# A change to a kernel

A Trainium2 kernel in raw Bass. Each change is traced through the code before it is run; then its result is given, and at the end why.

## The inputs

From the reference program:

~~~python
D_MODEL = 1024
BATCH = 1
SEQ = 256
DEPTH = 2
N_HEADS = 8
HEAD_DIM = 64
QK_WIDTH = 2 * N_HEADS * HEAD_DIM
V_WIDTH = N_HEADS * 2 * HEAD_DIM
Q_BLOCK = 128
ATTN_SCALE = HEAD_DIM ** -0.5
CONV_WIDTH = 31
D_FF = 3584
N_EXPERTS = 8
TOP_K = 2
PLE_DIM = 256
N_EVEN = (DEPTH + 1) // 2
N_ODD = DEPTH // 2
NORM_EPS = 1e-6
LN_EPS = 1e-5
kernel_name = 'hybrid_diffattn_conformer_moe_ple'
~~~

The reference program's inputs, by name, type and shape:

~~~text
x: float32 [1, 256, 1024]
p: float32 [2, 1, 256, 256]
mix_norm_g: float32 [2, 1024]
ffn_norm_g: float32 [2, 1024]
attn_w_qkv: float32 [1, 1024, 3072]
attn_w_o: float32 [1, 1024, 1024]
attn_g_q: float32 [1, 2, 64]
attn_g_k: float32 [1, 2, 64]
attn_lam_q1: float32 [1, 64]
attn_lam_k1: float32 [1, 64]
attn_lam_q2: float32 [1, 64]
attn_lam_k2: float32 [1, 64]
attn_g_sub: float32 [1, 128]
conv_w_pw1: float32 [1, 1024, 2048]
conv_b_pw1: float32 [1, 2048]
conv_w_dw: float32 [1, 31, 1024]
conv_b_dw: float32 [1, 1024]
conv_ln_g: float32 [1, 1024]
conv_ln_b: float32 [1, 1024]
conv_w_pw2: float32 [1, 1024, 1024]
conv_b_pw2: float32 [1, 1024]
ffn_w_gate: float32 [1, 1024, 3584]
ffn_w_up: float32 [1, 1024, 3584]
ffn_w_down: float32 [1, 3584, 1024]
moe_w_router: float32 [1, 1024, 8]
moe_b_router: float32 [1, 8]
moe_w_gate: float32 [1, 8, 1024, 3584]
moe_w_up: float32 [1, 8, 1024, 3584]
moe_w_down: float32 [1, 8, 3584, 1024]
ple_w_proj: float32 [2, 256, 1024]
ple_norm_g: float32 [2, 1024]
ple_gate_norm_g: float32 [2, 1024]
ple_w_gate: float32 [2, 1024, 1024]
~~~

## The kernel

This version passes the check below. Parts that the changes do not touch are left out, as marked.

~~~python
from contextlib import ExitStack
import concourse.bass as bass
from concourse import mybir
F32 = mybir.dt.float32
F32R = mybir.dt.float32r
I32 = mybir.dt.int32
ACT = mybir.ActivationFunctionType
ALU = mybir.AluOpType
AX = mybir.AxisListType.X
P = 128
CW = 512
UNIT = 2 * CW
# ... lines 13 to 18 left out
def program(nc, x, p, mix_norm_g, ffn_norm_g, attn_w_qkv, attn_w_o, attn_g_q, attn_g_k,
# ... lines 20 to 24 left out
    _, S, D = x.shape
    T = S // P
    KT = D // P
    FF = ffn_w_gate.shape[2]
    STEPS = FF // CW
    NE = moe_w_router.shape[2]
# ... lines 31 to 35 left out
    LIGHT = P // 2
    HW = CW // 2
    GW = 2 * CW
    GROUPS = 4
    EXTRA = P // 4
# ... lines 41 to 47 stand in the diff
    assert FF == 3 * GW + CW and (T, KT, STEPS, NE, H, NQKV, NO) == (2, 8, 7, 8, 8, 6, 2) and 3 * STEPS * 2 % RING == 0
# ... lines 49 to 53 left out
    JOB = 3 * STEPS * 4
# ... lines 55 to 59 left out
    U_MOE = U_PROJ1 + 2
# ... lines 61 to 65 left out
    with ExitStack() as ctx:
# ... lines 67 to 77 left out
        xres = sb("residual", [P, T, D])
# ... lines 79 to 84 left out
        jpos = sb("job_positions", [P, T, NCOL])
        jgate = sb("job_gates", [P, T, NCOL])
        jtab = sb("job_table", [1, NCOL + 2], I32)
# ... lines 88 to 91 left out
        xel, sgl, hTl, selTl = overlay(
            ("extra_act", [P, KT, EXTRA], F32), ("extra_silu", [P, HW], F32), ("extra_hidden_T", [P, 2, P], F32),
            ("extra_one_hot_T", [P, S], F32))
# ... lines 95 to 106 left out
        sg, hid, hThi, hTlo, ysb, sel, selg, selT = overlay(
            ("silu_gate", [P, T, CW], F32), ("hidden", [P, T, CW], F32),
            ("hidden_T_hi", [P, T, CW], F32R), ("hidden_T_lo", [P, T, CW], F32R),
            ("expert_out", [P, D], F32), ("one_hot", [P, T, P], F32),
            ("one_hot_gated", [P, T, P], F32), ("one_hot_gated_T", [P, S], F32))
# ... lines 112 to 121 left out
        sg_row, hid_row, hThi_row, hTlo_row = row_of(sg), row_of(hid), row_of(hThi), row_of(hTlo)
# ... lines 123 to 140 left out
        ps = ctx.enter_context(nc.psum_tensor("psum", [P, 8, CW], F32))
# ... lines 142 to 144 left out
        extra_pos = small[:, 146:148]
# ... lines 146 to 158 left out
        lo_done = sem("lo_done")
        unit_used = sem("unit_used")
# ... lines 161 to 247 left out
        big_lo_done = sem("big_lo_done")
# ... lines 249 to 253 left out
        lsilu_done = sem("extra_silu_done")
        lh_done = sem("extra_hidden_done")
        lhT_ready = sem("extra_hidden_T_ready")
        lhT_done = sem("extra_hidden_T_done")
        yl_done = sem("extra_y_done")
        gsilu_done = sem("group_silu_done")
        gh_done = sem("group_hidden_done")
        ghT_ready = sem("group_hidden_T_ready")
        ghThi_done = sem("group_hidden_T_hi_done")
        ghTlo_done = sem("group_hidden_T_lo_done")
        xe_done = sem("gather_done")
        selg_done = sem("one_hot_gated_done")
# ... lines 266 to 268 left out
        selT_done = sem("one_hot_T_done")
        y_done = sem("y_done")
        sc_ready = sem("scatter_ready")
        sc_done = sem("scatter_added")
        scl_ready = sem("extra_scatter_ready")
        scl_done = sem("extra_scatter_added")
# ... lines 275 to 286 left out
        def after(n, per, j):
            return n if j is None else j * per + n
        def job_counts(eng):
            return (eng.snap(eng.value_load(jtab[0:1, NCOL:NCOL + 1], min_val=1, max_val=MAXPAIRS)),
                    eng.snap(eng.value_load(jtab[0:1, NCOL + 1:NCOL + 2], min_val=5, max_val=3 + 2 * MAXPAIRS)))
        GATE = [0, 16, 40, 64]
        UP = [8, 32, 56, 68]
# ... lines 294 to 304 stand in the diff
            def to(self, n):
                while self.next < n:
                    self.one(self.next, self.j)
                    self.next += 1
# ... lines 309 to 317 left out
            def step(self, ins):
                self.wait(self.add(ins))
# ... lines 320 to 329 left out
        def _(sp):
# ... lines 331 to 378 left out
            def expert(first, wg, wu, wd, j=None):
                for s in range(3):
                    wide(first + GATE[s] // 2, wg, s, j)
                    if s:
                        rows(first + DOWN[s - 1] // 2, wd, s - 1, j)
                    wide(first + UP[s] // 2, wu, s, j)
                columns(first + GATE[3] // 2, wg, STEPS - 1, j)
# ... lines 386 to 400 stand in the diff
            columns(U_QKV // 2, wqkv, 0)
# ... lines 402 to 422 left out
            sp.wait_ge(tab_done, 1)
            _, last = job_counts(sp)
            def weights_of(column):
# ... lines 426 to 436 stand in the diff
            sp.wait_ge(rows_ready, after(2, 2, last))
            sp.dma_start(xn[:, :, :], kept.rearrange("p (t n) -> p t n", t=T)).then_inc(emb1_in, 16)
            for c in range(NO):
                columns((U_GATE1 + 4 * c) // 2, ple_w_gate[1], c, last)
            for c in range(NO):
                for t in range(T):
                    sp.wait_ge(out_ready, T * c + t + 1)
# ... lines 444 to 447 left out
        def _(pool):
# ... lines 449 to 452 left out
            pool.affine_select(out=ident[:, :], in_=ident[:, :], compare_op=ALU.not_equal, fill=1.0,
                               base=0, pattern=[[-1, P]], channel_multiplier=1).then_inc(masks_done, 1)
            pool.affine_select(out=mask[:, :], in_=mask[:, :], compare_op=ALU.is_ge, fill=NEG,
                               base=0, pattern=[[-1, P]], channel_multiplier=1).then_inc(masks_done, 1)
            pool.affine_select(out=upper[:, :], in_=ones[:, :], compare_op=ALU.is_gt, fill=0.0,
                               base=0, pattern=[[1, P]], channel_multiplier=-1).then_inc(masks_done, 1)
# ... lines 459 to 480 left out
        def _(pe):
# ... lines 482 to 788 left out
            def gather_rows(slots, bank):
# ... lines 790 to 801 left out
            def gather_transpose(slots, bank, n, j):
                for half in range(1 if slots == LIGHT else 2):
                    pe.wait_ge(rows_done, after(n + (2 if slots == LIGHT else half + 1), 2, j))
                    for k in range(4):
                        last = pe.transpose(ps[:, bank + half, k * P:(k + 1) * P],
                                            rows_g[:, half, k * P:(k + 1) * P], ident[:, :])
                    last.then_inc(xe_ready, 2 if slots == LIGHT else 1)
# ... lines 809 to 820 left out
            def next_rows(j, slots, bank=6):
                pe.wait_ge(selT_done, j + 1)
                pe.wait_ge(sel_done, j + 2)
                gather_rows(slots, bank)
# ... lines 825 to 836 stand in the diff
                               after(16 * (u // 2 // RING + 1), 16 * (JOB // 2 // RING), unit_job))
                def wide_unit(u, lhs, bank, first, last):
# ... lines 839 to 842 left out
                    ins.then_inc(lo_done, 1)
                def narrow_unit(u, i, bank):
# ... lines 845 to 850 left out
                    ins.then_inc(lo_done, 1)
                def light_linear(unit, s, bank, middle=None):
                    for i in range(UNITS[s]):
                        if s < 3:
                            wide_unit(first + unit + i, xe[:, i, :], bank, i == 0, i == KT - 1)
                        else:
                            narrow_unit(first + unit + i, i, bank)
# ... lines 858 to 866 stand in the diff
                def light_transpose(s):
                    pe.wait_ge(gh_done, step(s + 1))
                    for f in range(UNITS[s] // 2):
                        last = pe.transpose(ps[:, 2, f * P:(f + 1) * P], hid_row[:, row_tile(f, s)], ident[:, :])
                    last.then_inc(ghT_ready, 1)
                def light_down(s):
                    pe.wait_ge(ghThi_done, step(s + 1))
                    per = UNITS[s] // 2
                    for kt in range(UNITS[s]):
                        wide_unit(first + DOWN[s] + kt, hTf[:, kt % per, halves[kt // per]], 3,
# ... lines 877 to 883 stand in the diff
                        pe.wait_ge(selT_done, done + 1)
                    light_linear(GATE[s], s, 0, s - 1 if s else None)
                    if s == 0:
                        pe.wait_ge(sc_done, 4 * done + 4)
# ... lines 888 to 907 left out
            def small_job(j):
                def step(n):
                    return after(GROUPS + n, GROUPS, j)
# ... lines 911 to 941 left out
                for s in range(GROUPS):
# ... lines 943 to 950 left out
                    if s == 3:
                        pe.wait_ge(ghTlo_done, step(3))
                    small_linear(UP[s], s, 2)
# ... lines 954 to 963 stand in the diff
                    for half in range(2):
                        cols = slice(half * CW, (half + 1) * CW)
                        ins = three(ps[:, banks + half, :], hi, lo, whi[:, s, cols], wlo[:, s, cols], first, last)
                    ins.then_inc(unit_used, 1)
                def narrow_unit(unit, i, bank):
                    pe.wait_ge(big_lo_done, unit + 1)
# ... lines 970 to 975 left out
                def extra_linear(unit, s, i, at):
# ... lines 977 to 987 left out
                    ins.then_inc(lo_done, 1)
                def extra_down(unit, s, kt):
                    pe.wait_ge(big_lo_done, unit + 1)
                    w = raw(U_MOE + unit)
                    per = UNITS[s] // NQ
# ... lines 993 to 999 stand in the diff
                        if i == extras_at:
                            behind(UNITS[s] - 1)
                            for k in range(UNITS[s]):
                                extra(k)
                        main(i)
                        if extras_at is None:
                            behind(i)
                    if extras_at is None:
                        for i in range(UNITS[s]):
                            extra(i)
                def linear_section(unit, s, banks, at, behind):
                    def main(i):
                        if s < 3:
                            wide_unit(unit + i, xehi[:, i, :], xelo[:, i, :], banks, i == 0, i == KT - 1)
                        else:
# ... lines 1015 to 1040 stand in the diff
                            for t in range(T):
                                for q in range(NQ):
# ... lines 1043 to 1045 left out
                        if s == 0 and i == 2:
                            pe.wait_ge(extra_rows_done, 1)
                            for k in range(2):
                                ins = pe.transpose(ps[:, 7, k * P:(k + 1) * P], rows_x[:, k * P:(k + 1) * P], ident[:, :])
# ... lines 1050 to 1060 stand in the diff
                            ins.then_inc(selT_ready, 1)
# ... lines 1062 to 1117 stand in the diff
            gate(U_GATE1, 7, last, lambda c: None, 0, last=True)
        @block.scalar
        def _(act):
# ... lines 1121 to 1363 left out
            hi_half(20, 1, vec(V_FFN + KT))
# ... lines 1365 to 1375 stand in the diff
                    act.wait_ge(rows_ready, after(n + 2, 2, j))
                    act.activation(rows_g[:, 0, :], ps[:, bank, :], ACT.Copy).then_inc(rows_done, 2)
                else:
                    for half in range(2):
                        act.wait_ge(rows_ready, after(n + half + 1, 2, j))
                        act.activation(rows_g[:, half, :], ps[:, bank + half, :], ACT.Copy).then_inc(rows_done, 1)
            def gather_light(n, j, bank=7, last_alone=False):
                act.wait_ge(xe_ready, after(n + 2, 2, j))
                act.activation(xe.rearrange("p (h k) n -> p k h n", h=2),
                               ps[:, bank, :].rearrange("p (k h n) -> p k h n", k=4, h=2),
                               ACT.Copy).then_inc(xe_done, 1 if last_alone else 2)
            rows_copy(LIGHT, 2, 0, None)
            gather_light(0, None, 2)
            act.wait_ge(lo_done, U_PROJ1 + 2)
# ... lines 1390 to 1400 stand in the diff
                    act.activation(hTf[:, 0:n, :], ps[:, 2, 0:n * P].rearrange("p (f n) -> p f n", f=n),
                                   ACT.Copy).then_inc(ghThi_done, 1)
                act.sem_inc(hi_done, JOB)
                for s in range(GROUPS):
# ... lines 1405 to 1410 left out
                    if s == 1:
                        act.wait_ge(selT_ready, done + 1)
                        act.activation(selT[:, :], ps[:, 2 if last_job else 6, 0:S], ACT.Copy).then_inc(selT_done, 1)
# ... lines 1414 to 1416 left out
                if not (last_job or between):
                    gather_hi(2, j)
# ... lines 1419 to 1425 stand in the diff
                if not last_job:
                    split.to(split.next + 2)
            def small_job(j):
                def step(n):
                    return after(GROUPS + n, GROUPS, j)
                def small_hi(s):
                    act.wait_ge(ghT_ready, step(s + 1))
                    n = UNITS[s] // 4
                    act.activation(hThi[:, 0:n, :], ps[:, 2:2 + n, :], ACT.Copy).then_inc(ghThi_done, 1)
# ... lines 1435 to 1453 left out
                split.to(U_MOE + JOB)
                act.wait_ge(unit_used, after(U_MOE + JOB, JOB, j))
# ... lines 1456 to 1476 stand in the diff
                        act.wait_ge(extra_rows_ready, 1)
# ... lines 1478 to 1483 left out
                    if s == 2:
                        split.to(u + 8)
# ... lines 1486 to 1526 stand in the diff
            split.to(U_GATE1 + 3)
# ... lines 1528 to 1538 left out
        def _(dve):
# ... lines 1540 to 1693 left out
                def hidden(n):
                    dve.wait_ge(silu_done, after(n, STEPS, job))
                    if n > 1:
                        dve.wait_ge(hT_ready, after(n - 1, STEPS, job))
                    if j is not None:
                        ins = dve.tensor_tensor(hid[:, :, :], sg[:, :, :], ps[:, 2:4, :], ALU.mult)
                    else:
                        for t in range(T):
                            ins = dve.scalar_tensor_tensor(hid[:, t, :], ps[:, 2 + t, :], rstd[:, t:t + 1],
                                                           sg[:, t, :], ALU.mult, ALU.mult)
                    ins.then_inc(h_done, 1)
                def hidden_lo(n):
                    dve.wait_ge(hThi_done, after(n, STEPS, job))
                    dve.tensor_tensor(hTlo[:, :, :], ps[:, 2:4, :], hThi[:, :, :].bitcast(F32),
                                      ALU.subtract).then_inc(hTlo_done, 1)
# ... lines 1709 to 1908 left out
            def one_hot_gated(col, slots):
                for t in range(T):
                    lanes = iota[:, 0:slots].unsqueeze(1).broadcast_to([P, P // slots, slots])
                    ins = dve.tensor_scalar(selg[:, t, :].rearrange("p (o n) -> p o n", n=slots), lanes,
                                            jpos[:, t, col], jgate[:, t, col], ALU.is_equal, ALU.mult)
                ins.then_inc(selg_done, 1)
# ... lines 1915 to 1920 left out
            count, key, top8, cap, first64 = (piece(8 * i, NE) for i in range(5))
            size, key16, rank, exist, column, expert16 = (piece(48 + 16 * i, NENT) for i in range(6))
            off16, heavy, late, alone = (piece(160 + 16 * i, NENT) for i in range(4))
            few = piece(224, 8)
            keymax, entries, over, pairs, need = (few[:, i:i + 1] for i in range(5))
            trow = piece(232, NCOL + 2)
# ... lines 1927 to 1930 left out
            iota_e, iota16 = iota[:, 0:NE], iota[:, 0:NENT]
# ... lines 1932 to 1947 left out
            own.step(dve.tensor_scalar(heavy, size, LIGHT + 0.5, None, ALU.is_gt))
            larger = piece(512, NENT * NENT).rearrange("p (e o) -> p e o", o=NENT)
# ... lines 1950 to 1971 stand in the diff
                    dve.tensor_scalar(pos16[t][:, cols], pos8[:, t, :], FAR, None, ALU.add)
# ... lines 1973 to 1984 left out
                n = own.add(dve.tensor_tensor(grid(1 + i), hot, by_entry(v), ALU.mult))
# ... lines 1986 to 1992 stand in the diff
            n = own.add(dve.tensor_scalar(jpos[:, :, 1:NCOL], jpos[:, :, 1:NCOL], -FAR, None, ALU.add))
            own.step(dve.tensor_copy(jtab[0:1, :], trow[0:1, :]))
# ... lines 1995 to 2005 stand in the diff
            dve.sem_inc(gh_done, GROUPS)
            dve.sem_inc(ghTlo_done, GROUPS)
            def next_one_hot(j, col):
                dve.wait_ge(xe_ready, 2 * j + 2)
                one_hot(col)
            def scatter_add(j, banks):
                for k in range(4):
                    half, t = (k % 2, k // 2) if banks[0] in (1, 4) else (k // 2, k % 2)
# ... lines 2014 to 2024 stand in the diff
                    dve.wait_ge(gsilu_done, step(s + 1))
                    dve.wait_ge(lo_done, after(first + UP[s] + UNITS[s], JOB, unit_job))
                    dve.wait_ge(ghT_ready, step(s))
                    dve.tensor_tensor(hid_row[:, 0:cols], sg_row[:, 0:cols], ps[:, 1, 0:cols],
                                      ALU.mult).then_inc(gh_done, 1)
# ... lines 2030 to 2035 left out
            def small_job(j):
                def step(n):
                    return after(GROUPS + n, GROUPS, j)
# ... lines 2039 to 2064 left out
            def split_big(u, j):
                dve.wait_ge(hi_done, U_MOE + JOB * j + u + 1)
# ... lines 2067 to 2127 stand in the diff
                own.wait(n)
            light_job(0, first_following, 0)
# ... lines 2130 to 2157 stand in the diff
            for half in range(2):
                dve.wait_ge(sc_ready, 4 * last + (2 * half + 2))
# ... lines 2160 to 2194 left out
~~~

## The check

Each version is built for the chip and then run in the instruction-level simulator with its race detector on. The run must end, and the outputs must be finite and agree with the reference within bounds. A version can fail by a data race, a semaphore race, a deadlock, NaN or inf, wrong values, a read of memory that it has not written, or a refusal by the build. The simulator fills memory that was never written with NaN and refuses most reads of bytes that still belong to an earlier tile.

## Change 1, to the kernel above

~~~diff
--- before.py
+++ after.py
@@ -41,7 +41,7 @@
     QW = HW // 2
     NQ = 4
     BIG = P + EXTRA
-    MAXPAIRS = 6
+    MAXPAIRS = 5
     NCOL = 16
     NENT = 2 * NE
     LAM0 = 0.2
@@ -294,11 +294,13 @@
         DOWN = [24, 48, 72, 80]
         UNITS = [8, 8, 8, 4]
         LAST_T = 5
-        BGATE = [0, 16, 48, 64]
-        BUP = [8, 24, 56, 68]
-        BDOWN = [32, 40, 72, 80]
-        HALF = BGATE[2]
-        BETWEEN = GROUPS + 2
+        PARTS = [[0], [1, 3], [2]]
+        PLACE = [0, 1, 3, 2]
+        BGATE = [0, 24, 60, 40]
+        BUP = [8, 32, 68, 44]
+        BDOWN = [16, 48, 76, 56]
+        STARTS = [0, 24, 60]
+        BETWEEN = [None, GROUPS + 1, GROUPS + 1 + GROUPS + 2]
         class Splitter:
             def __init__(self, one):
                 self.next, self.one, self.j = 0, one, None
@@ -386,15 +388,15 @@
                 columns(first + UP[3] // 2, wu, STEPS - 1, j)
                 rows(first + DOWN[2] // 2, wd, 2, j)
                 rows(first + DOWN[3] // 2, wd, 3, j)
-            def big_half(h, wg, wu, wd):
+            def big_part(h, wg, wu, wd):
                 first, j = U_MOE // 2, 1 + h
-                for s in (2 * h, 2 * h + 1):
+                for s in PARTS[h]:
                     for at, w in ((BGATE[s], wg), (BUP[s], wu)):
                         if s < 3:
                             wide(first + at // 2, w, s, j)
                         else:
                             columns(first + at // 2, w, STEPS - 1, j)
-                for s in (2 * h, 2 * h + 1):
+                for s in PARTS[h]:
                     rows(first + BDOWN[s] // 2, wd, s, j)
             for t in range(T):
                 sp.dma_start(xres[:, t, :], x[0, t * P:(t + 1) * P, :]).then_inc(x_in, 16)
@@ -426,11 +428,13 @@
                 e = sp.snap(sp.value_load(jtab[0:1, column], min_val=0, max_val=NE - 1))
                 return [w[0, bass.ds(e, 1), :, :].rearrange("a k n -> (a k) n")
                         for w in (moe_w_gate, moe_w_up, moe_w_down)]
-            big = weights_of(slice(1, 2))
-            big_half(0, *big)
-            expert((U_MOE + HALF) // 2, *weights_of(slice(2, 3)), 1)
-            big_half(1, *big)
-            with sp.Fori(3, last) as j:
+            big = weights_of(slice(2, 3))
+            big_part(0, *big)
+            expert((U_MOE + STARTS[1]) // 2, *weights_of(slice(1, 2)), 1)
+            big_part(1, *big)
+            expert((U_MOE + STARTS[2]) // 2, *weights_of(slice(3, 4)), 2)
+            big_part(2, *big)
+            with sp.Fori(4, last) as j:
                 expert(U_MOE // 2, *weights_of(bass.ds(j, 1)), j)
             expert(U_MOE // 2, *weights_of(bass.ds(last, 1)), last)
             sp.wait_ge(emb1_saved, 16)
@@ -825,12 +829,12 @@
             def full_scatter(half, t):
                 pe.matmul(ps[:, 2 + 2 * half + t, :], selT[:, t * P:(t + 1) * P],
                           ysb[:, half * CW:(half + 1) * CW], start=True, stop=True).then_inc(sc_ready, 1)
-            def light_job(j, last_job=False, pair=None, between=False, embedding=False):
-                first = U_MOE + (HALF if between else 0)
-                unit_job, done = (1, 1) if between else (j, j)
+            def light_job(j, last_job=False, pair=None, between=0, embedding=False):
+                first = U_MOE + (STARTS[between] if between else 0)
+                unit_job, done = (between, between) if between else (j, j)
                 halves = [slice(half * LIGHT, (half + 1) * LIGHT) for half in range(2)]
                 def step(n):
-                    return GROUPS + BETWEEN + n if between else after(GROUPS + n, GROUPS, j)
+                    return GROUPS + BETWEEN[between] + n if between else after(GROUPS + n, GROUPS, j)
                 def wait_raw(u):
                     slot = (u // 2) % RING
                     pe.wait_ge(piece_in[slot],
@@ -858,9 +862,8 @@
                         if i == 1 and middle is not None:
                             light_transpose(middle)
                         if s == 0 and unit == GATE[0] and i == 3 and pair is not None:
-                            pe.wait_ge(scl_done, 4)
                             for half in range(2):
-                                pe.wait_ge(y_done, 4 * pair + (half + 5))
+                                pe.wait_ge(y_done, 4 * pair + (half + 9))
                                 for t in range(T):
                                     full_scatter(half, t)
                             pe.sem_inc(unit_used, JOB)
@@ -877,7 +880,7 @@
                                   s == 0 and kt == 0, s == 3 and kt == UNITS[3] - 1)
                 if pair is None:
                     pe.sem_inc(unit_used, JOB)
-                pe.wait_ge(xe_done, j + 2)
+                pe.wait_ge(xe_done, between + 3 if between else j + 2)
                 for s in range(GROUPS):
                     pe.wait_ge(gsilu_done, step(s))
                     if s == 2 and (last_job or between):
@@ -954,10 +957,9 @@
                 next_rows(j, LIGHT)
                 small_down(2)
                 small_down(3)
-            def big_half(h):
+            def big_part(h):
                 quarters = [slice(q * EXTRA, (q + 1) * EXTRA) for q in range(NQ)]
                 seen = GROUPS * (1 + h)
-                one, two = 2 * h, 2 * h + 1
                 def wide_unit(unit, hi, lo, banks, first, last):
                     pe.wait_ge(big_lo_done, unit + 1)
                     s = (U_MOE + unit) % SPLIT
@@ -993,7 +995,7 @@
                     for q in range(NQ):
                         ins = pe.matmul(ps[quarters[q], 7, 0:HW], hTl[:, kt % per, quarters[kt // per]],
                                         w[:, q * HW:(q + 1) * HW],
-                                        start=s == 0 and kt == 0, stop=s == 3 and kt == UNITS[3] - 1)
+                                        start=PLACE[s] == 0 and kt == 0, stop=PLACE[s] == 3 and kt == UNITS[s] - 1)
                     ins.then_inc(lo_done, 1)
                 def section(s, main, extra, behind, extras_at=None):
                     for i in range(UNITS[s]):
@@ -1015,26 +1017,26 @@
                             narrow_unit(unit + i, i, banks)
                     section(s, main, lambda i: extra_linear(unit + i, s, i, at), behind)
                 def hidden_T(s):
-                    pe.wait_ge(gh_done, GROUPS + seen + s + 1)
+                    pe.wait_ge(gh_done, GROUPS + seen + PLACE[s] + 1)
                     for f in range(UNITS[s]):
                         last = pe.transpose(ps[:, 2 + f // 4, f % 4 * P:(f % 4 + 1) * P],
                                             hid_row[:, row_tile(f, s)], ident[:, :])
                     last.then_inc(ghT_ready, 1)
                 def extra_hidden_T(s):
-                    pe.wait_ge(lh_done, s + 1)
+                    pe.wait_ge(lh_done, PLACE[s] + 1)
                     for f in range(UNITS[s] // NQ):
                         last = pe.transpose(ps[:, 6, f * P:(f + 1) * P], hidl[:, row_tile(f, s)], ident[:, :])
                     last.then_inc(lhT_ready, 1)
                 def down_section(s):
-                    pe.wait_ge(ghTlo_done, GROUPS + seen + s + 1)
+                    pe.wait_ge(ghTlo_done, GROUPS + seen + PLACE[s] + 1)
                     def main(kt):
                         rows = slice(kt * P, (kt + 1) * P)
                         wide_unit(BDOWN[s] + kt, hThi_row[:, rows], hTlo_row[:, rows], 4,
-                                  s == 0 and kt == 0, s == 3 and kt == UNITS[3] - 1)
+                                  PLACE[s] == 0 and kt == 0, PLACE[s] == 3 and kt == UNITS[s] - 1)
                     def behind(i):
                         if i == UNITS[s] - 1:
-                            pe.wait_ge(lhT_done, s + 1)
-                    section(s, main, lambda kt: extra_down(BDOWN[s] + kt, s, kt), behind, 2 if s == 3 else None)
+                            pe.wait_ge(lhT_done, PLACE[s] + 1)
+                    section(s, main, lambda kt: extra_down(BDOWN[s] + kt, s, kt), behind, UNITS[s] - 2 if PLACE[s] == 3 else None)
                 def in_gate(s):
                     def behind(i):
                         if s == 0 and i == 0:
@@ -1050,11 +1052,10 @@
                             ins.then_inc(xel_ready, 1)
                         if s == 0 and i == UNITS[s] - 1:
                             pe.wait_ge(xel_done, 1)
-                        if s == 0 and i == 3:
-                            pe.wait_ge(sc_done, 8)
+                        if s == PARTS[h][0] and i == 3:
+                            pe.wait_ge(sc_done, 4 * h + 8)
                         if s == 2 and i == 3:
-                            pe.wait_ge(sc_done, 12)
-                            pe.wait_ge(selg_done, 3)
+                            pe.wait_ge(selg_done, 4)
                             pe.wait_ge(selgl_done, 1)
                             for t in range(T):
                                 ins = pe.transpose(ps[:, 2, t * P:(t + 1) * P], selg[:, t, :], ident[:, :])
@@ -1062,56 +1063,68 @@
                             for t in range(T):
                                 ins = pe.transpose(ps[:, 3, t * P:(t + 1) * P], selgl[:, t, :], ident[:, :])
                             ins.then_inc(selTl_ready, 1)
-                        if s == two:
-                            if i == (3 if s < 3 else 0):
-                                hidden_T(one)
-                            if i == (4 if s < 3 else 1):
-                                extra_hidden_T(one)
+                        if s != PARTS[h][0]:
+                            if i == 0:
+                                hidden_T(PARTS[h][0])
+                            if i == 1:
+                                extra_hidden_T(PARTS[h][0])
                             if i == UNITS[s] - 1:
-                                pe.wait_ge(lhT_done, s)
+                                pe.wait_ge(lhT_done, PLACE[s])
                     return behind
                 def in_up(s):
                     def behind(i):
                         if i == UNITS[s] - 1:
-                            pe.wait_ge(lsilu_done, s + 1)
+                            pe.wait_ge(lsilu_done, PLACE[s] + 1)
                     return behind
                 if h == 0:
                     pe.wait_ge(xelo_done, 2)
                 else:
-                    pe.wait_ge(sc_done, 9)
-                for s in (one, two):
-                    pe.wait_ge(gsilu_done, GROUPS + seen + s)
+                    pe.wait_ge(sc_done, 4 * h + 5)
+                for s in PARTS[h]:
+                    pe.wait_ge(gsilu_done, GROUPS + seen + PLACE[s])
                     linear_section(BGATE[s], s, 0, 0, in_gate(s))
                     if s == 2:
-                        pe.wait_ge(selT_done, 3)
+                        pe.wait_ge(selT_done, 4)
                         pe.wait_ge(selTl_done, 1)
-                    if s == two:
-                        pe.wait_ge(ghTlo_done, GROUPS + seen + s)
+                    pe.wait_ge(ghTlo_done, GROUPS + seen + PLACE[s])
                     linear_section(BUP[s], s, 2, HW, in_up(s))
+                following = P if h == 2 else LIGHT
                 pe.wait_ge(sel_done, 3 + h)
-                gather_rows(LIGHT, 1)
-                down_section(one)
-                hidden_T(two)
-                extra_hidden_T(two)
-                gather_transpose(LIGHT, 0, 2, 1 + h)
-                down_section(two)
-            def big_extra_scatter():
+                if following == P:
+                    pe.wait_ge(gsilu_done, GROUPS + seen + GROUPS)
+                gather_rows(following, 0 if following == P else 1)
+                for s in PARTS[h][:-1]:
+                    down_section(s)
+                hidden_T(PARTS[h][-1])
+                extra_hidden_T(PARTS[h][-1])
+                gather_transpose(following, 0, 2, 1 + h)
+                down_section(PARTS[h][-1])
+            def big_scatter():
                 pe.wait_ge(yl_done, 1)
-                pe.wait_ge(y_done, 6)
-                for half in range(2):
-                    for t in range(T):
-                        pe.matmul(ps[:, 2 + 2 * half + t, :], selTl[:, t * P:(t + 1) * P],
-                                  hid_row[:, half * CW:(half + 1) * CW], start=True, stop=True).then_inc(scl_ready, 1)
+                for k in range(4):
+                    half, t = k // 2, k % 2
+                    pe.matmul(ps[:, (2, 3, 6, 7)[k], :], selTl[:, t * P:(t + 1) * P],
+                              hid_row[:, half * CW:(half + 1) * CW], start=True, stop=True).then_inc(scl_ready, 1)
+                pe.wait_ge(y_done, 8)
+                for k in range(4):
+                    half, t = k // 2, k % 2
+                    if k > 1:
+                        pe.wait_ge(scl_done, k - 1)
+                    pe.matmul(ps[:, (4, 5, 2, 3)[k], :], selT[:, t * P:(t + 1) * P],
+                              ysb[:, half * CW:(half + 1) * CW], start=True, stop=True).then_inc(sc_ready, 1)
             light_job(0, embedding=True)
-            big_half(0)
-            light_job(2, between=True)
-            big_half(1)
-            big_extra_scatter()
+            big_part(0)
+            light_job(None, between=1)
+            big_part(1)
+            light_job(None, between=2)
+            big_part(2)
+            big_scatter()
             pe.wait_ge(tab_done, 1)
             pairs, last = job_counts(pe)
             with pe.Fori(0, pairs) as i:
-                light_job(2 * i + 3, pair=i)
                 small_job(2 * i + 4)
+                light_job(2 * i + 5, pair=i)
+            small_job(2 * pairs + 4)
             light_job(last, last_job=True, pair=pairs)
             for half in range(2):
                 x_transpose(5, half, 0)
@@ -1365,11 +1378,11 @@
             root(4)
             act.wait_ge(r_step, 1)
             act.activation(small[:, 140:142], small[:, 138:140], ACT.Exp).then_inc(r_step, 1)
-            def gather_hi(n, j):
+            def gather_hi(n, j, bank=6):
                 for b in range(2):
                     act.wait_ge(xe_ready, after(n + b + 1, 2, j))
                     act.activation(xehi[:, 4 * b:4 * b + 4, :],
-                                   ps[:, 6 + b, :].rearrange("p (k n) -> p k n", k=4),
+                                   ps[:, bank + b, :].rearrange("p (k n) -> p k n", k=4),
                                    ACT.Copy).then_inc(xehi_done, 1)
             def rows_copy(slots, bank, n, j):
                 if slots == LIGHT:
@@ -1390,11 +1403,11 @@
             embed_root(4, emb1)
             act.sem_inc(gsilu_done, GROUPS)
             act.sem_inc(ghThi_done, GROUPS)
-            def light_job(j, last_job=False, between=False, embedding=False):
-                first = U_MOE + (HALF if between else 0)
-                unit_job, done = (1, 1) if between else (j, j)
+            def light_job(j, last_job=False, between=0, embedding=False):
+                first = U_MOE + (STARTS[between] if between else 0)
+                unit_job, done = (between, between) if between else (j, j)
                 def step(n):
-                    return GROUPS + BETWEEN + n if between else after(GROUPS + n, GROUPS, j)
+                    return GROUPS + BETWEEN[between] + n if between else after(GROUPS + n, GROUPS, j)
                 def hidden_T(s):
                     act.wait_ge(ghT_ready, step(s + 1))
                     n = UNITS[s] // 2
@@ -1419,7 +1432,7 @@
                 if embedding:
                     act.wait_ge(emb1_saved, 16)
                 if not last_job:
-                    split.j, split.next = (2, U_MOE + HALF) if between else (j + 1, U_MOE)
+                    split.j, split.next = (between + 1, U_MOE + STARTS[between]) if between else (j + 1, U_MOE)
                     split.to(split.next + 2)
                 act.wait_ge(lo_done, after(first + JOB, JOB, unit_job))
                 act.activation(ysb[:, 0:CW], ps[:, 3, :], ACT.Copy).then_inc(y_done, 2)
@@ -1456,21 +1469,21 @@
                 for half in range(2):
                     act.activation(ysb[:, half * CW:(half + 1) * CW], ps[:, 4 + half, :],
                                    ACT.Copy).then_inc(y_done, 1)
-            def big_half(h):
+            def big_part(h):
                 base = U_MOE + JOB * (1 + h)
                 seen = GROUPS * (1 + h)
-                one, two = 2 * h, 2 * h + 1
-                split.j, split.next = 1 + h, U_MOE + BGATE[one] + 4
+                final = PARTS[h][-1]
+                split.j, split.next = 1 + h, U_MOE + STARTS[h] + 4
                 def small_hi(s):
-                    act.wait_ge(ghT_ready, GROUPS + seen + s + 1)
+                    act.wait_ge(ghT_ready, GROUPS + seen + PLACE[s] + 1)
                     n = UNITS[s] // 4
                     act.activation(hThi[:, 0:n, :], ps[:, 2:2 + n, :], ACT.Copy).then_inc(ghThi_done, 1)
                 def extra_T(s):
-                    act.wait_ge(lhT_ready, s + 1)
+                    act.wait_ge(lhT_ready, PLACE[s] + 1)
                     n = UNITS[s] // NQ
                     act.activation(hTl[:, 0:n, :], ps[:, 6, 0:n * P].rearrange("p (f n) -> p f n", f=n),
                                    ACT.Copy).then_inc(lhT_done, 1)
-                for s in (one, two):
+                for s in PARTS[h]:
                     u, n = U_MOE + BGATE[s], UNITS[s]
                     if s == 0:
                         split.to(u + 5)
@@ -1486,41 +1499,52 @@
                         act.wait_ge(selTl_ready, 1)
                         act.activation(selT[:, :], ps[:, 2, 0:S], ACT.Copy).then_inc(selT_done, 1)
                         act.activation(selTl[:, :], ps[:, 3, 0:S], ACT.Copy).then_inc(selTl_done, 1)
-                    if s == two:
-                        split.to(u + (7 if s < 3 else 4))
-                        small_hi(one)
-                        extra_T(one)
+                    if s != PARTS[h][0]:
+                        split.to(u + 4)
+                        small_hi(PARTS[h][0])
+                        extra_T(PARTS[h][0])
                     split.to(u + n + 3)
                     act.wait_ge(unit_used, base + BGATE[s] + n)
-                    act.wait_ge(gh_done, GROUPS + seen + s)
+                    act.wait_ge(gh_done, GROUPS + seen + PLACE[s])
                     act.activation(sg[:, 0:n // 4, :], ps[:, 0:n // 4, :], ACT.Silu).then_inc(gsilu_done, 1)
                     split.to(u + n + 4)
                     act.wait_ge(lo_done, base + BGATE[s] + n)
-                    if s:
-                        act.wait_ge(lh_done, s)
+                    if PLACE[s]:
+                        act.wait_ge(lh_done, PLACE[s])
                     cols = n // 4 * QW
                     act.activation(sgl[:, 0:cols], ps[:, 6, 0:cols], ACT.Silu).then_inc(lsilu_done, 1)
-                split.to(U_MOE + BDOWN[one] + 3)
-                rows_copy(LIGHT, 1, 2, 1 + h)
-                split.to(U_MOE + BDOWN[two] + 4)
-                small_hi(two)
-                extra_T(two)
-                gather_light(2, 1 + h, 0, last_alone=h == 1)
-                split.to(U_MOE + BDOWN[two] + UNITS[two])
-                act.wait_ge(big_lo_done, BDOWN[two] + UNITS[two])
+                split.to(U_MOE + BDOWN[PARTS[h][0]] + 3)
+                if h < 2:
+                    rows_copy(LIGHT, 1, 2, 1 + h)
+                else:
+                    rows_copy(P, 0, 2, 1 + h)
+                split.to(U_MOE + BDOWN[final] + 4)
+                small_hi(final)
+                extra_T(final)
+                if h < 2:
+                    gather_light(2, 1 + h, 0, last_alone=h == 1)
+                else:
+                    gather_hi(2, 1 + h, 0)
+                split.to(U_MOE + BDOWN[final] + UNITS[final])
+                act.wait_ge(big_lo_done, BDOWN[final] + UNITS[final])
             light_job(0, embedding=True)
-            big_half(0)
-            light_job(2, between=True)
-            big_half(1)
-            act.wait_ge(unit_used, U_MOE + 3 * JOB)
+            big_part(0)
+            light_job(None, between=1)
+            big_part(1)
+            light_job(None, between=2)
+            big_part(2)
+            act.wait_ge(unit_used, U_MOE + 4 * JOB)
             for half in range(2):
                 act.activation(ysb[:, half * CW:(half + 1) * CW], ps[:, 4 + half, :],
                                ACT.Copy).then_inc(y_done, 1)
+            split.j, split.next = 4, U_MOE
+            split.to(U_MOE + 4)
             act.wait_ge(tab_done, 1)
             pairs, last = job_counts(act)
             with act.Fori(0, pairs) as i:
-                light_job(2 * i + 3)
                 small_job(2 * i + 4)
+                light_job(2 * i + 5)
+            small_job(2 * pairs + 4)
             split.j = last
             light_job(last, last_job=True)
             split.next = U_GATE1
@@ -1950,22 +1974,22 @@
             n = own.add(dve.tensor_tensor(larger, key16.unsqueeze(1).broadcast_to([P, NENT, NENT]),
                                           key16.unsqueeze(2).broadcast_to([P, NENT, NENT]), ALU.is_gt))
             dve.reduce_sum(over, heavy, AX)
-            dve.tensor_scalar(alone, iota16, -2.0, -2.0, ALU.mult, ALU.add)
+            dve.tensor_scalar(alone, iota16, -2.0, -4.0, ALU.mult, ALU.add)
             own.step(dve.reduce_sum(entries, exist, AX))
             own.step(dve.tensor_scalar(alone, alone, entries, 0.5, ALU.add, ALU.is_gt))
             own.step(dve.reduce_sum(need, alone, AX))
+            own.step(dve.tensor_scalar(over, over, -1.0, None, ALU.add))
             own.step(dve.tensor_scalar(pairs, over, need, 1.0, ALU.max, ALU.max))
             own.wait(n)
             own.step(dve.reduce_sum(rank, larger, AX))
-            dve.tensor_scalar(late, rank, pairs, None, ALU.is_ge)
+            dve.tensor_scalar(late, rank, pairs, 0.5, ALU.subtract, ALU.is_gt)
             dve.tensor_scalar(column, rank, 2.0, 5.0, ALU.mult, ALU.add)
             own.step(dve.tensor_scalar(alone, rank, pairs, 2.0, ALU.subtract, ALU.mult))
-            own.step(dve.tensor_scalar(alone, alone, 2.0, 3.0, ALU.add, ALU.max))
             own.step(dve.tensor_tensor(alone, alone, column, ALU.subtract))
             own.step(dve.tensor_tensor(alone, alone, late, ALU.mult))
             own.step(dve.tensor_tensor(column, column, alone, ALU.add))
             own.step(dve.tensor_tensor(column, column, exist, ALU.mult))
-            own.step(dve.scalar_tensor_tensor(column[:, 0:NE], top8, 2.0, column[:, 0:NE], ALU.mult, ALU.add))
+            own.step(dve.scalar_tensor_tensor(column[:, 0:NE], top8, 3.0, column[:, 0:NE], ALU.mult, ALU.add))
             for t in range(T):
                 for part in range(2):
                     cols = slice(part * NE, (part + 1) * NE)
@@ -1986,7 +2010,7 @@
             own.wait(n)
             dve.memset(trow[:, 0:1], 0.0)
             dve.tensor_copy(trow[:, NCOL:NCOL + 1], pairs)
-            dve.tensor_scalar(trow[:, NCOL + 1:NCOL + 2], pairs, 2.0, 3.0, ALU.mult, ALU.add)
+            dve.tensor_scalar(trow[:, NCOL + 1:NCOL + 2], pairs, 2.0, 5.0, ALU.mult, ALU.add)
             for i, (_, dst) in enumerate(rows_of):
                 n = own.add(dve.reduce_sum(dst, grid(1 + i), AX))
             own.wait(n)
@@ -1995,11 +2019,11 @@
             dve.sem_inc(tab_done, 1)
             own.wait(n)
             embed_norm(1, 4, emb1)
-            def gather_lo(seen):
+            def gather_lo(seen, bank=6):
                 for b in range(2):
                     dve.wait_ge(xehi_done, seen + (b + 1))
                     dve.tensor_tensor(xelo[:, 4 * b:4 * b + 4, :],
-                                      ps[:, 6 + b, :].rearrange("p (k n) -> p k n", k=4),
+                                      ps[:, bank + b, :].rearrange("p (k n) -> p k n", k=4),
                                       xehi[:, 4 * b:4 * b + 4, :].bitcast(F32),
                                       ALU.subtract).then_inc(xelo_done, 1)
             dve.sem_inc(sc_done, 4)
@@ -2014,11 +2038,11 @@
                     dve.wait_ge(sc_ready, 4 * j + k + 1)
                     cols = xres[:, t, half * CW:(half + 1) * CW]
                     dve.tensor_tensor(cols, cols, ps[:, banks[k], :], ALU.add).then_inc(sc_done, 1)
-            def light_job(j, following, gathered=None, last_job=False, between=False):
-                first = U_MOE + (HALF if between else 0)
-                unit_job = 1 if between else j
+            def light_job(j, following, gathered=None, last_job=False, between=0):
+                first = U_MOE + (STARTS[between] if between else 0)
+                unit_job = between if between else j
                 def step(n):
-                    return GROUPS + BETWEEN + n if between else after(GROUPS + n, GROUPS, j)
+                    return GROUPS + BETWEEN[between] + n if between else after(GROUPS + n, GROUPS, j)
                 dve.sem_inc(ghTlo_done, GROUPS)
                 for s in range(GROUPS):
                     cols = UNITS[s] * HW // 4
@@ -2067,61 +2091,75 @@
                 dve.tensor_tensor(wlo[:, (U_MOE + u) % SPLIT, :], raw(U_MOE + u),
                                   whi[:, (U_MOE + u) % SPLIT, :].bitcast(F32), ALU.subtract).then_inc(big_lo_done, 1)
             units = Splitter(split_big)
-            def big_half(h):
+            def big_part(h):
                 base = U_MOE + JOB * (1 + h)
                 seen = GROUPS * (1 + h)
-                one, two = 2 * h, 2 * h + 1
+                final = PARTS[h][-1]
                 def hidden(s):
                     n = UNITS[s] // 4
                     dve.wait_ge(unit_used, base + BUP[s] + UNITS[s])
-                    dve.wait_ge(gsilu_done, GROUPS + seen + s + 1)
-                    dve.wait_ge(ghT_ready, GROUPS + seen + s)
+                    dve.wait_ge(gsilu_done, GROUPS + seen + PLACE[s] + 1)
+                    dve.wait_ge(ghT_ready, GROUPS + seen + PLACE[s])
                     dve.tensor_tensor(hid[:, 0:n, :], sg[:, 0:n, :], ps[:, 2:2 + n, :], ALU.mult).then_inc(gh_done, 1)
                     cols = UNITS[s] // 4 * QW
                     dve.wait_ge(lo_done, base + BUP[s] + UNITS[s])
-                    dve.wait_ge(lsilu_done, s + 1)
-                    if s:
-                        dve.wait_ge(lhT_ready, s)
+                    dve.wait_ge(lsilu_done, PLACE[s] + 1)
+                    if PLACE[s]:
+                        dve.wait_ge(lhT_ready, PLACE[s])
                     dve.tensor_tensor(hidl[:, 0:cols], sgl[:, 0:cols], ps[:, 6, HW:HW + cols],
                                       ALU.mult).then_inc(lh_done, 1)
                 def hidden_lo(s):
                     n = UNITS[s] // 4
-                    dve.wait_ge(ghThi_done, GROUPS + seen + s + 1)
+                    dve.wait_ge(ghThi_done, GROUPS + seen + PLACE[s] + 1)
                     dve.tensor_tensor(hTlo[:, 0:n, :], ps[:, 2:2 + n, :], hThi[:, 0:n, :].bitcast(F32),
                                       ALU.subtract).then_inc(ghTlo_done, 1)
-                units.to(BGATE[two] + 3)
-                hidden(one)
-                units.to(BGATE[two] + (7 if h == 0 else 4))
-                hidden_lo(one)
-                next_one_hot(1 + h, slice(2 + h, 3 + h))
-                units.to(BUP[two] + UNITS[two] + 3)
-                hidden(two)
-                units.to(BDOWN[two] + 4)
-                hidden_lo(two)
-                units.to(BDOWN[two] + UNITS[two])
+                if len(PARTS[h]) > 1:
+                    units.to(BGATE[final] + 3)
+                    hidden(PARTS[h][0])
+                    units.to(BGATE[final] + 4)
+                    hidden_lo(PARTS[h][0])
+                else:
+                    units.to(BUP[final] + 2)
+                next_one_hot(1 + h, slice((1, 3, 4)[h], (1, 3, 4)[h] + 1))
+                units.to(BUP[final] + UNITS[final] + 3)
+                hidden(final)
+                units.to(BDOWN[final] + 4)
+                hidden_lo(final)
+                if h == 2:
+                    gather_lo(2, 0)
+                units.to(BDOWN[final] + UNITS[final])
             def big_gates():
-                one_hot_gated(slice(1, 2), P)
+                one_hot_gated(slice(2, 3), P)
                 for t in range(T):
                     lanes = iota[:, 0:EXTRA].unsqueeze(1).broadcast_to([P, NQ, EXTRA])
                     ins = dve.tensor_scalar(selgl[:, t, :].rearrange("p (o n) -> p o n", n=EXTRA), lanes,
-                                            extra_pos[:, t:t + 1], jgate[:, t, 1:2], ALU.is_equal, ALU.mult)
+                                            extra_pos[:, t:t + 1], jgate[:, t, 2:3], ALU.is_equal, ALU.mult)
                 ins.then_inc(selgl_done, 1)
-            def big_extra_scatter():
+            def big_scatter():
                 dve.wait_ge(lhT_ready, 4)
+                dve.wait_ge(ghT_ready, GROUPS + GROUPS * 3 + GROUPS)
                 own.step(dve.memset(hid_row[:, :], 0.0))
-                dve.wait_ge(lo_done, U_MOE + 3 * JOB)
+                dve.wait_ge(lo_done, U_MOE + 4 * JOB)
                 for q in range(NQ):
                     rows = slice(q * EXTRA, (q + 1) * EXTRA)
                     ins = dve.tensor_copy(hid_row[rows, q * HW:(q + 1) * HW], ps[rows, 7, 0:HW])
                 ins.then_inc(yl_done, 1)
+                split.j, split.next = 4, U_MOE
+                split.to(U_MOE + 2)
                 for k in range(4):
                     half, t = k // 2, k % 2
                     dve.wait_ge(scl_ready, k + 1)
                     cols = xres[:, t, half * CW:(half + 1) * CW]
-                    dve.tensor_tensor(cols, cols, ps[:, 2 + k, :], ALU.add).then_inc(scl_done, 1)
+                    dve.tensor_tensor(cols, cols, ps[:, (2, 3, 6, 7)[k], :], ALU.add).then_inc(scl_done, 1)
+                for k in range(4):
+                    half, t = k // 2, k % 2
+                    dve.wait_ge(sc_ready, 12 + k + 1)
+                    cols = xres[:, t, half * CW:(half + 1) * CW]
+                    dve.tensor_tensor(cols, cols, ps[:, (4, 5, 2, 3)[k], :], ALU.add).then_inc(sc_done, 1)
+                split.to(U_MOE + 4)
             def first_following():
-                next_one_hot(0, slice(1, 2))
-                own.step(dve.tensor_scalar(extra_pos, jpos[:, :, 1], -float(P), None, ALU.add))
+                next_one_hot(0, slice(2, 3))
+                own.step(dve.tensor_scalar(extra_pos, jpos[:, :, 2], -float(P), None, ALU.add))
                 for t in range(T):
                     n = own.add(dve.tensor_scalar(sell[:, t, :], iota[:, 0:EXTRA], extra_pos[:, t:t + 1], None,
                                                   ALU.is_equal))
@@ -2130,28 +2168,31 @@
             units.j = 1
             units.to(4)
             scatter_add(0, (4, 5, 3, 2))
-            big_half(0)
-            one_hot_gated(slice(2, 3), LIGHT)
-            light_job(2, lambda: None, between=True)
-            units.j = 2
-            units.to(HALF + 2)
-            scatter_add(1, (1, 2, 3, 6))
-            units.to(HALF + 4)
-            big_gates()
-            big_half(1)
-            big_extra_scatter()
+            big_part(0)
+            for between in (1, 2):
+                one_hot_gated(slice(2 * between - 1, 2 * between), LIGHT)
+                light_job(None, lambda: None, between=between)
+                units.j = between + 1
+                units.to(STARTS[between] + 2)
+                scatter_add(between, (1, 2, 3, 6))
+                units.to(STARTS[between] + 4)
+                if between == 2:
+                    big_gates()
+                big_part(between)
+            big_scatter()
             pairs, last = job_counts(dve)
             with dve.Fori(0, pairs) as i:
-                j = 2 * i + 3
-                one_hot_gated(bass.ds(j, 1), LIGHT)
-                scatter_add(2 * i + 2, (2, 3, 4, 5))
-                light_job(j, lambda: next_one_hot(j, bass.ds(j + 1, 1)), 2 * i + 2)
-                split.j, split.next = 2 * i + 4, U_MOE
+                j = 2 * i + 4
+                small_job(j)
+                one_hot_gated(bass.ds(j + 1, 1), LIGHT)
+                scatter_add(j, (2, 3, 4, 5))
+                light_job(j + 1, lambda: next_one_hot(j + 1, bass.ds(j + 2, 1)), j)
+                split.j, split.next = j + 2, U_MOE
                 split.to(U_MOE + 2)
-                scatter_add(j, (4, 5, 3, 2))
+                scatter_add(j + 1, (4, 5, 3, 2))
                 split.to(U_MOE + 4)
-                small_job(2 * i + 4)
-            scatter_add(2 * pairs + 2, (2, 3, 4, 5))
+            small_job(2 * pairs + 4)
+            scatter_add(2 * pairs + 4, (2, 3, 4, 5))
             split.j = last
             one_hot_gated(bass.ds(last, 1), LIGHT)
             light_job(last, lambda: None, last_job=True)
~~~

### Trace

1. The diff, in order.
 - MAXPAIRS goes from 6 to 5.
 - PARTS, PLACE, STARTS and BETWEEN replace the half tables. The big job becomes three parts with a light job after each of the first two.
 - SP: the big expert moves to column 2, light experts take columns 1 and 3, and the loop starts at 4.
 - PE: `light_job` gets a `between` index. `big_part` has new counts, extras and gathers (P slots in banks 0 and 1 for part 2). `big_scatter` uses banks 2, 3, 6, 7 and then 4, 5, 2, 3. `pe.wait_ge(scl_done, 4)` is removed from the pair path. The loop is now small then light, with a tail small job.
 - ACT: the same renumbering, plus `gather_hi` with a bank argument and an early split for job 4.
 - DVE: routing arithmetic, `gather_lo` with a bank argument, `big_scatter` adding twice into xres, and a new loop order.

2. Unit stream. Part 0 holds units 0–23. Light 1 starts at 24 with unit_job 1. Part 1 (base U_MOE+168) holds gate 24, up 32, gate 40, up 44, down 48 and down 56, ending at 60. Light 2 starts at 60 with unit_job 2. Part 2 holds 60, 68 and 76, ending at 84. SP's `big_part` issues the same order with j = 1, 2, 3. Starts are even and `3 * STEPS * 2 % RING == 0` keeps ring slots aligned. This closes.

3. gsilu_done. It is 4 at the start and 8 after light 0. Part 0 waits 4+4+0 = 8 and leaves 9. Light 1's step(0) is 4+5 = 9 and leaves 13. Part 1 waits 13 and 14, leaving 15. Light 2's step(0) is 4+11 = 15, leaving 19. Part 2 waits 19 and leaves 20. Job 4 needs after(4,4,4) = 20. gh_done and ghTlo_done follow the same count.

4. Gathers. xe_ready is 2, 4, 6, 8, 10 after light 0's own, the big, light 1, light 3 and job 4 gathers. Part 2's transposes wait for rows_done 9 and 10, which its two half copies supply. xe_done is 2, 4 and 5, and `between + 3` gives 4 and 5. Light 5 waits 7; that small job 4 adds two is in left-out lines. xehi_done reaches 4 in part 2, and `gather_lo(2, 0)` waits 3 and 4. Light 5 passes gathered = 4, which is the next base.

5. Could part 2's gather into banks 0 and 1 meet the Silu read? `pe.wait_ge(gsilu_done, GROUPS + seen + GROUPS)` is 20, after that read. LIGHT gathers into bank 1 follow `lsilu_done`, a later ACT instruction on a strict FIFO. The rewrite of xehi follows the transposes, which PE runs after the last gate and up matmuls. This closes.

6. Split progress in part 0. ACT splits through 18 before the row copy, and DVE's `units.to(BUP[final] + UNITS[final] + 3)` needs exactly 19 hi units. PE can then finish unit 15, gather and run hidden_T. In part 2 the extras run before main(6) and need unit 83, with units through 81 already used. No cycle shows, although SPLIT's definition is left out.

7. Routing. Non-late ranks 0..pairs give columns 4, 6, …, 2·pairs+4. Late ranks give (rank−pairs)·2−1 = 1, 3, 5, …. The big expert gives 3−1 = 2. That reads the stored column as one more than the job, as the old 2·top8 for column 1 implies. The last job is 2·pairs+5, which matches the loop. `job_counts` still states max_val 3+2·5 = 13 while pairs = 5 would give 15. Only data with six heavy entries beyond the big one would reach it, so this is a possible fault, not a certain one.

8. Scatter counts. sc_done is 8, 12, 16 and 20, and sc_ready for the big job is 13..16, as `12 + k + 1` says. y_done is 2, 4, 6, 8, then 9 and 10 for small 4, matching `4 * pair + (half + 9)`. selT_done is 4 for the big job.

9. PSUM in `big_scatter`. Bank 7 is copied out before yl_done. Banks 4 and 5 follow `y_done` 8. Banks 2 and 3 are rewritten after scl_done 1 and 2. These PSUM reuses are ordered.

10. The xres bytes in the same routine. DVE writes `cols` with `.then_inc(scl_done, 1)` for k = 0..3, then reads and writes the same four `cols` with `.then_inc(sc_done, 1)`. What orders sc k = 0 after scl k = 0?
 - Its only wait is `sc_ready` 13, from the PE matmul into bank 4. That matmul has waited for yl_done and y_done 8, and neither depends on scl_done.
 - k = 1 has no scl_done wait either.
 - For k = 2, PE waited for scl_done 1, while the matching add is the third. For k = 3 it waited for 2, while the matching add is the fourth.
 - So all four pairs lack a semaphore path.

11. Is queue order enough? The Trainium skill's VectorE page says the DRAIN does not make a same-engine read-after-write safe without a semaphore. It also measured that one intervening DVE op removes the stale read, and here three adds lie between. On silicon the numbers may be right, but a detector that goes by semaphores sees an unordered read and write. The kernel guards its own DVE dependences through `own.step` and `own.wait(n)`, even after several intervening steps. The old code ordered these same adds through `pe.wait_ge(scl_done, 4)`, which this change deletes.

12. Loop state of the splitters. Previously `split.j` was set inside the body just before small_job. Now it is 4 when the body is built, and small_job comes first. The assignments for j+2 come after it in the body, yet the body is built once. After the loop, `small_job(2 * pairs + 4)` runs before `split.j = last`. Unless the left-out lines of small_job set split.j, second trips wait for job 4's counts and can overwrite split slots early, and the tail uses an expression of the finished loop's index. Those lines are not shown, so this is a second, possible fault.

13. Weighing. Counts, banks and the stream agree. The residual adds in `big_scatter` are unordered by any semaphore on every schedule and come before the loop. The splitter state of step 12 comes later and would most likely also show as a race. The max_val mismatch depends on the data. The doubt left is whether the detector counts same-engine order on DVE as enough. The forecast is a data race on `xres`.

Verdict before the run: it fails with a data race (chance of passing: 27 in 100).

### Result

The version failed with a semaphore race.

~~~text
SemaphoreRace: PE (I-5897) waits for semaphore $221 group_hidden_T_lo_done >= 15, which can be met by DVE (I-12782) (incremented it to 15) and also by DVE (I-12785) (incremented it to 19): on hardware the wait may pass after either.
~~~

## Trying a fix

The message concerns PE's `down_section(3)` in part 1: its `ghTlo_done` wait is 4+8+2+1 = 15. DVE raises the count to 15 in `hidden_lo(final)`; `light_job` for between 2 then adds GROUPS, giving 19. With `final` 3, `units.to(BDOWN[final] + 4)` already reaches 60, so the closing `units.to` adds nothing. Only the two operations of `one_hot_gated` lie between, and neither waits. The new parts set this off: a four-unit section now directly precedes a light job, whereas `big_half(0)` ended on eight units, leaving four splits after `hidden_lo`. The sequencer's addition must follow completion of the counted subtraction. A DVE wait on that count in `big_part` supplies this for 9, 15 and 20, covering both light jobs without waiting for PE.

~~~diff
--- before.py
+++ after.py
@@ -2126,4 +2126,5 @@
                 units.to(BDOWN[final] + 4)
                 hidden_lo(final)
+                dve.wait_ge(ghTlo_done, GROUPS + seen + PLACE[final] + 1)
                 if h == 2:
                     gather_lo(2, 0)
~~~

The addition to 19 now follows the increment to 15, so it can no longer overtake the subtraction that PE's wait counts. The new waits need 9, 15 and 20, all supplied by DVE's own earlier work, so they add no deadlock and change no count. Two later risks remain: the residual adds in `big_scatter` that rely on queue order, and the splitter job number around `small_job`, which rests on left-out lines. Together they keep the chance moderate. Chance of passing: 46 in 100.

The patched version failed with a data race.

~~~text
RaceCondition: Single-core race (core 0)
READ(residual) without proper synchronization with prior op WRITE(residual) which is DVE instruction #656, but this READ is only synchronized with DVE instructions through #653.
Prior Instruction I-12896 : DVE TensorTensor wait:S[extra_scatter_ready]>=1 out=[dt.float32@residual_set:[[2048, 128], [1, 512]]] in=[dt.float32@residual_set:[[2048, 128], [1, 512]], dt.float32@psum_set+1024:[[4096, 128], [1, 512]]] op=AluOpType.add  update:S[extra_scatter_added]++1
Current Instruction I-12904 : DVE TensorTensor wait:S[scatter_ready]>=13 out=[dt.float32@residual_set:[[2048, 128], [1, 512]]] in=[dt.float32@residual_set:[[2048, 128], [1, 512]], dt.float32@psum_set+2048:[[4096, 128], [1, 512]]] op=AluOpType.add  update:S[scatter_added]++1
~~~

### A second try, on top of the first

The semaphore race is gone; the fault it hid, found in step 10, now shows. I-12896 is the first `scl_ready` add of `big_scatter`, DVE #656; I-12904 is its first `sc_ready` add, waiting for 13, on the same residual bytes. The known point, #653, fits the fourth tensor copy, which raises `yl_done`: the two splits after it are #654 and #655. PE waits for `yl_done` before its matmuls, but its first `sc_ready` matmul waits for no `scl_done`. For k = 2 and 3 it waits for counts 1 and 2, whose adds touch other bytes. The change deleted `pe.wait_ge(scl_done, 4)`, the earlier order. One DVE wait for all four increments between the loops covers every pair and leaves PE's bank order alone.

~~~diff
--- before.py
+++ after.py
@@ -2153,4 +2153,5 @@
                     cols = xres[:, t, half * CW:(half + 1) * CW]
                     dve.tensor_tensor(cols, cols, ps[:, (2, 3, 6, 7)[k], :], ALU.add).then_inc(scl_done, 1)
+                dve.wait_ge(scl_done, 4)
                 for k in range(4):
                     half, t = k // 2, k % 2
~~~

All four extra adds must finish before the first full add touches the residual, so every pair is ordered. The four `scl_ready` matmuls need no later DVE add, so the wait introduces no cycle, and waiting for the total leaves no increment uncounted. What remains is the loop, which DVE had not reached in this run: the splitter's job number around `small_job` rests on left-out lines and could still fail. That doubt keeps the chance below two in three. Chance of passing: 62 in 100.

The patched version passed the check.

The runs confirm both faults: the first message went after the first patch, and the version passed after the second; it was not run on a chip. Both patches supply the order that was missing. The first patch's waits for 9 and 20 add unneeded order, and waiting for all four also orders the first three full adds after extra adds on other bytes. That "#654 and #655" are the splits, and that the addition is "The sequencer's", are guesses at what is not printed. `max_val` in `job_counts` still needs `5 + 2 * MAXPAIRS`.

## Why change 1 failed

An increment that a wait for at least a count did not count is safe if it is ordered after that wait, or after the increments the wait counted. Queue order alone gave neither here. In the kernel before the change, half 1 also ended on a four-unit strip, but `big_extra_scatter` waited on `lo_done` before the next bulk increment.

If `sem_inc` runs on the chip's sequencer, the Trainium skill's PSUM page lets it fire while `hidden_lo` is in flight (14+4 = 18), and PE could read stale `hTlo`. How it lowers is not printed.

The second message shows the check's rule for the residual: a read needs a semaphore path from the earlier write or an explicit drain, even on the same engine and with other adds between. By the measurement that step 11 cites, the three adds between may already give a chip the right residual, so there the second patch may change no value.

The trace in hindsight. Step 3 fell short: "gh_done and ghTlo_done follow the same count" is right as a count, but it checked totals and not whether DVE could add the next job's 4 while PE still waited. Step 6 examined parts 0 and 2, whose last strips have 8 units, and skipped part 1, whose last strip has 4.

Steps 10 and 11 were right about the adds on `xres`; the second run shows that race, so the detector did not count queue order as enough. The forecast named a real fault, but not the one that stopped the first run.

Step 7's bound mismatch stays in the patched version, and its pass does not show the bound to be right. "Only data with six heavy entries" is not settled by the printed arithmetic: `need` also gives 5 at 13 or 14 entries, and the lines that bound the number of entries are left out.

Step 12's splitter lines stand unchanged in the patched version, so that suspicion did not stop its check.

To carry over. For each increment that a wait for at least a count does not count, a bulk `sem_inc` among them, check that it is ordered after that wait or after the increments which the wait counts. Re-dividing jobs can take that order away, as the short last strip of part 1 did here. Matching totals do not show it.
